# A change to a kernel

A Trainium2 kernel in raw Bass. Each change is traced through the code before it is run; then its result is given, and at the end why.

## The inputs

From the reference program:

~~~python
D_MODEL = 1024
BATCH = 1
SEQ = 512
DEPTH = 2
N_A_LAYERS = DEPTH // 2
N_B_LAYERS = DEPTH - N_A_LAYERS
GLA_HEADS = 4
GLA_DK = D_MODEL // 2 // GLA_HEADS
GLA_DV = D_MODEL // GLA_HEADS
GLA_GATE_RANK = 16
GLA_GATE_NORM = 16.0
GLA_CHUNK = 64
FOX_HEADS = 16
FOX_DH = D_MODEL // FOX_HEADS
FOX_BLOCK = 128
N_EXPERTS = 16
N_GROUPS = 4
EXPERTS_PER_GROUP = N_EXPERTS // N_GROUPS
TOP_K = 2
D_EXPERT = D_MODEL // 2
ALPHA = float((2 * DEPTH) ** 0.25)
BETA = float((8 * DEPTH) ** -0.25)
LN_EPS = 1e-5
RMS_EPS = 1e-6
kernel_name = "yoco_gla_fox_grouped_moe_deepnorm"
_drawn_inputs = setup_inputs
def setup_inputs(seed: int = 0) -> dict:
    key = jax.random.key(seed)
    ks = jax.random.split(key, 24)
    def nrm(k, shape, scale):
        return jax.random.normal(k, shape, jnp.float32) * scale
    HK = GLA_HEADS * GLA_DK
    HV = GLA_HEADS * GLA_DV
    FD = FOX_HEADS * FOX_DH
    s_in = D_MODEL ** -0.5
    x = nrm(ks[0], (BATCH, SEQ, D_MODEL), 1.0)
    gla_w_in = jnp.concatenate([
        nrm(ks[1], (N_A_LAYERS, D_MODEL, 2 * HK), s_in),
        nrm(ks[2], (N_A_LAYERS, D_MODEL, HV), s_in * BETA),
        nrm(ks[3], (N_A_LAYERS, D_MODEL, HV + GLA_GATE_RANK), s_in),
    ], axis=-1)
    gla_w_gk = nrm(ks[4], (N_A_LAYERS, GLA_GATE_RANK, HK), GLA_GATE_RANK ** -0.5)
    gla_b_gk = nrm(ks[5], (N_A_LAYERS, HK), 0.1)
    gla_norm_g = 1.0 + nrm(ks[6], (N_A_LAYERS, GLA_DV), 0.02)
    gla_w_out = nrm(ks[7], (N_A_LAYERS, HV, D_MODEL), (HV ** -0.5) * BETA)
    kv_w = jnp.concatenate([
        nrm(ks[8], (D_MODEL, FD), s_in),
        nrm(ks[9], (D_MODEL, FD), s_in * BETA),
        nrm(ks[10], (D_MODEL, FOX_HEADS), s_in),
    ], axis=-1)
    forget_bias = jax.random.uniform(ks[11], (FOX_HEADS,), jnp.float32, minval=1.0, maxval=4.0)
    fox_w_qg = nrm(ks[12], (N_B_LAYERS, D_MODEL, 2 * FD), s_in)
    fox_w_out = nrm(ks[13], (N_B_LAYERS, FD, D_MODEL), (FD ** -0.5) * BETA)
    router_w = nrm(ks[14], (D_MODEL, N_EXPERTS), s_in)
    router_bias = nrm(ks[15], (N_EXPERTS,), 0.01)
    moe_w_gate = nrm(ks[16], (DEPTH, N_EXPERTS, D_MODEL, D_EXPERT), s_in)
    moe_w_up = nrm(ks[17], (DEPTH, N_EXPERTS, D_MODEL, D_EXPERT), s_in)
    moe_w_down = nrm(ks[18], (DEPTH, N_EXPERTS, D_EXPERT, D_MODEL), (D_EXPERT ** -0.5) * BETA)
    ln_g = 1.0 + nrm(ks[19], (DEPTH, 2, D_MODEL), 0.02)
    ln_b = nrm(ks[20], (DEPTH, 2, D_MODEL), 0.02)
    return {"x": x, "gla_w_in": gla_w_in, "gla_w_gk": gla_w_gk, "gla_b_gk": gla_b_gk,
            "gla_norm_g": gla_norm_g, "gla_w_out": gla_w_out, "kv_w": kv_w,
            "forget_bias": forget_bias, "fox_w_qg": fox_w_qg, "fox_w_out": fox_w_out,
            "router_w": router_w, "router_bias": router_bias, "moe_w_gate": moe_w_gate,
            "moe_w_up": moe_w_up, "moe_w_down": moe_w_down, "ln_g": ln_g, "ln_b": ln_b}
def setup_inputs(seed=0):
    import zlib
    import numpy as np
    out = dict(_drawn_inputs(seed))
    spreads = {}
    factors = {'gla_norm_g': 2.938}
    for name, (base, spread) in spreads.items():
        noise = np.random.default_rng([zlib.crc32(name.encode()), seed]).standard_normal(out[name].shape)
        drawn = base * np.exp(spread * noise) if base else spread * noise
        out[name] = __import__('jax').numpy.asarray(drawn.astype(out[name].dtype))
    for name, factor in factors.items():
        out[name] = (out[name] * factor).astype(out[name].dtype)
    return out
~~~

## The kernel

This version passes the check below. Parts that the changes do not touch are left out, as marked.

~~~python
from contextlib import ExitStack
import concourse.bass as bass
from concourse import mybir
F32 = mybir.dt.float32
F32R = mybir.dt.float32r
BF16 = mybir.dt.bfloat16
I32 = mybir.dt.int32
U32 = mybir.dt.uint32
ALU = mybir.AluOpType
ACT = mybir.ActivationFunctionType
AX = mybir.AxisListType
P = 128
BANK = 512
class Steps:
    def __init__(self, sem):
        self.sem, self.n = sem, 0
    def mark(self, ins):
        self.n += 1
        ins.then_inc(self.sem, 1)
    def settle(self, eng):
        eng.wait_ge(self.sem, self.n)
def yoco_trunk(nc, x, gla_w_in, gla_w_gk, gla_b_gk, gla_norm_g, gla_w_out, kv_w, forget_bias, fox_w_qg,
               fox_w_out, router_w, router_bias, moe_w_gate, moe_w_up, moe_w_down, ln_g, ln_b, out):
    _, S, D = x.shape
    DEPTH, E, _, DE = moe_w_gate.shape
# ... lines 26 to 33 left out
    GROUPS = 4
    EPG = E // GROUPS
    T = S // P
    TABLES = 6
    K = D // P
    KE = DE // P
    CPT = P // CH
    ALPHA = float((2 * DEPTH) ** 0.25)
    LN_EPS, RMS_EPS, GATE_NORM = 1e-5, 1e-6, 16.0
    BIG = float(4 * S)
# ... lines 44 to 68 left out
    for e_ in range(E + 1):
        if e_ < E:
            turns += [("gate", e_), ("up", e_)]
        if e_ >= 1:
            turns.append(("down", e_ - 1))
    def half_of(kind, e, h):
        return 2 * turns.index((kind, e)) + h
# ... lines 76 to 78 left out
        L, p = (0, n) if n < fox0 else (1, n - fox0)
        return L, p, 2 * p % PAIRED, (2 * p + 1) % PAIRED
    def released_for(n, high):
        L, p, lo_slot, hi_slot = mix_piece(n)
# ... lines 83 to 86 left out
    with ctx:
        def sb(name, shape, dt=F32):
            return ctx.enter_context(nc.sbuf_tensor(name, shape, dt))
        def sem(name):
            return ctx.enter_context(nc.semaphore(name))
# ... lines 92 to 108 left out
        rw = sb("rw", [P, K, 2, E], F32R)
# ... lines 110 to 113 left out
        row_id = sb("row_id", [P, T])
# ... lines 115 to 129 left out
        ones_b = sb("ones_b", [P, P], BF16)
        picked_b = sb("picked_b", [P, T, E], BF16)
        ranks = sb("ranks", [P, T, E])
        ps = ctx.enter_context(nc.psum_tensor("ps", [P, 8, BANK], F32))
# ... lines 134 to 175 left out
        info = spare[:, 3 * BANK:3 * BANK + T * E * 4].rearrange("p (t e c) -> p t e c", t=T, c=4)
        rt = [at(14656 + 64 * n, T, E) for n in range(12)]
        rs = [at(14656 + 64 * 12 + 16 * n, T, GROUPS) for n in range(8)]
        rv = [at(14656 + 64 * 14 + 4 * n, T) for n in range(8)]
        total = at(14656 + 64 * 14 + 32, E)[0:1, :]
# ... lines 181 to 191 left out
        tp_done, tp_act, tp_dve = sem("tp_done"), sem("tp_act"), sem("tp_dve")
        proj_done = sem("proj_done")
        ev_act, ev_dve = sem("ev_act"), sem("ev_dve")
        dve_step, act_step, pool_step = sem("dve_step"), sem("act_step"), sem("pool_step")
        gr_done, gr_ev, z_done, z_min, z_abs, z_ln, gk_ready = (
            sem(n) for n in ("gr_done", "gr_ev", "z_done", "z_min", "z_abs", "z_ln", "gk_ready"))
        bc_done, bc_exp, decayed = sem("bc_done"), sem("bc_exp"), sem("decayed")
        kt_done, kt_ev, att_done, att_ev = sem("kt_done"), sem("kt_ev"), sem("att_done"), sem("att_ev")
        kv_done, st_done, o_done, o_ev, sq_done = (
            sem(n) for n in ("kv_done", "st_done", "o_done", "o_ev", "sq_done"))
        rms_in, rms_out, normed = sem("rms_in"), sem("rms_out"), sem("normed")
        gated = sem("gated")
        lnp_loaded = sem("lnp_loaded")
        ln_stats, ln_rstd, ln_ready = sem("ln_stats"), sem("ln_rstd"), sem("ln_ready")
        h_stored = sem("h_stored")
# ... lines 207 to 212 stand in the diff
        gathered = [sem("gathered0"), sem("gathered1")]
        scattered = [sem("scattered0"), sem("scattered1")]
        xt_done, xt_ev = sem("xt_done"), sem("xt_ev")
        silu_done, hid_done, y_ev = sem("silu_done"), sem("hid_done"), sem("y_ev")
        ht_done, ht_high, ht_ev, xt_high = (sem(n) for n in ("ht_done", "ht_high", "ht_ev", "xt_high"))
        c_copy, c_rank, c_hot, c_tbl, c_idx, c_gat, c_xt, c_xe = (
            sem("cold_" + n) for n in ("copy", "rank", "hot", "tbl", "idx", "gathered", "xt", "xt_ev"))
        c_gu, c_silu, c_hid, c_ht, c_he, c_y, c_ya, c_yd, c_sca = (
            sem("cold_" + n) for n in ("gate_up", "silu", "hid", "ht", "ht_ev", "y", "y_act", "y_dve", "scattered"))
        h_scaled, sums_begun = sem("h_scaled"), sem("sums_begun")
        sums_loaded = [sem(f"sums_loaded{n}") for n in range(T)]
        fl_done, fl_z, fl_ln, f_ready, cum_done, cum_ev, cum_stored = (
            sem(n) for n in ("fl_done", "fl_z", "fl_ln", "f_ready", "cum_done", "cum_ev", "cum_stored"))
        cum_put = [sem("cum_put0"), sem("cum_put1")]
        sc_done, sc_masked, sc_max, p_done, pt_done, pt_ev, pv_done, pv_ev = (
# ... lines 228 to 232 left out
        def plan(kind, piece, block, engine):
            units.append((kind, piece, block, engine))
# ... lines 235 to 269 left out
        TP_X, TP_MIX, TP_RT, TP_L0 = 0, [1, 4], [2, 5], 3
# ... lines 271 to 283 left out
        def _(sp):
# ... lines 285 to 310 left out
            def experts(L):
                for n in range(HALVES):
                    kind, e = turns[n // 2]
# ... lines 314 to 321 left out
                    w = {"gate": moe_w_gate, "up": moe_w_up, "down": moe_w_down}[kind]
# ... lines 323 to 338 left out
        def _(pool):
            own = Steps(pool_step)
# ... lines 341 to 345 left out
            def settle():
                pool.wait_ge(consts, n_const[0])
# ... lines 348 to 354 left out
            const(pool.iota(slot1[:, :], pattern=[[1, P]], base=1, channel_multiplier=0,
                            allow_small_or_imprecise_dtypes=True))
            const(pool.iota(iota_e[:, :], pattern=[[1, E]], base=0, channel_multiplier=0,
                            allow_small_or_imprecise_dtypes=True))
            const(pool.iota(row_id[:, :], pattern=[[P, T]], base=-int(BIG), channel_multiplier=1,
                            allow_small_or_imprecise_dtypes=True))
            settle()
# ... lines 362 to 372 left out
            settle()
# ... lines 374 to 388 left out
            def load_ln(N):
                L, which = divmod(N, 2)
                for m, w in enumerate((ln_g, ln_b)):
                    pool.dma_start(ln_p[:, m, :], w[L, which:which + 1, :].to_broadcast([P, D])
# ... lines 393 to 398 left out
            def scatter(src, rows, done):
                pool.sem_inc(moves, 1)
                pool.indirect_dma_start(out=sum_rows, out_offset=bass.IndirectOffsetOnAxis(ap=rows, axis=0),
                                        in_=src, in_offset=None, bounds_check=last_row, oob_is_err=False,
                                        compute_op=ALU.add).then_inc(done, 16)
# ... lines 404 to 483 left out
        def _(pe):
            def transpose_tile(turn, t, src):
                for kk in range(2):
                    if 4 * turn + t:
                        pe.wait_ge(tp_dve, 2 * (4 * turn + t) - 1 + kk)
# ... lines 489 to 498 left out
            def unit(u, frees=0):
                kind, piece, blk, _ = units[u]
# ... lines 501 to 507 left out
                for k in range(K):
                    if first and k % (K // CHUNKS) == 0:
                        pe.wait_ge(w_low, CHUNKS * piece + k // (K // CHUNKS) + 1)
                    if kind in ("qa", "ka", "qb", "kb"):
                        f = blk if kind in ("qa", "ka") else 2 * (blk[0] % 2) + blk[1]
# ... lines 513 to 523 left out
            def narrow(t, w):
                n = 2 * w.shape[3]
                for k in range(K):
                    for m, part in enumerate(hT_block(k, slice(t * P, (t + 1) * P))):
                        mm = pe.matmul(ps[:, 6, t * n:(t + 1) * n], part,
                                       w[:, k, :, :].rearrange("p a n -> p (a n)"),
                                       start=k == 0 and m == 0, stop=k == K - 1 and m == 1)
                return mm
            def tail(L):
                u0, src, _, _ = tails[L]
                for s in range(T):
                    unit(u0 + s, frees=1 if s == T - 1 else 0)
                for s in range(T + 1):
                    if s < T:
                        unit(u0 + T + s, frees=1 if s == T - 1 else 0)
                    if s >= 1:
                        pe.wait_ge(gated, 8 * L + T + s)
                        transpose_tile(TP_MIX[L], s - 1, src)
                for s in range(T + 2):
                    if s < T:
# ... lines 544 to 555 stand in the diff
                for t in range(T):
                    for s in range(t + 1):
                        before = upto_b if s == t else ones_b
# ... lines 559 to 565 stand in the diff
                if L == 0:
                    for s, n in ((c_tbl, 1), (c_xt, 2), (c_gu, 1), (c_ht, 1), (c_y, 1)):
                        pe.sem_inc(s, n)
                def table(e, hots):
                    for s in range(T):
                        mm = pe.matmul(ps[:, 7, 0:4], hots[:, s * P:(s + 1) * P],
                                       info[:, s, bass.ds(e, 1), :].rearrange("p e c -> p (e c)")
                                       if not isinstance(e, int) else info[:, s, e, :],
                                       start=s == 0, stop=s == T - 1)
                    return mm
                def turn_rows(src, done):
                    for kk in range(2):
                        for j in range(4):
                            mm = pe.transpose(ps[:, kk, j * P:(j + 1) * P],
                                              src[:, (4 * kk + j) * P:(4 * kk + j + 1) * P], ident[:, :])
                        mm.then_inc(done, 1)
# ... lines 582 to 585 left out
                def wide(o, left, kind, e):
                    for h in range(2):
                        n = half_of(kind, e, h)
                        pe.wait_ge(half_low, half_count(L, n))
                        _, high, low = (v.rearrange("p (k f) -> p k f", k=K // 2) for v in half_views(L, n))
                        for m in range(K // 2):
                            k = h * (K // 2) + m
                            rows = slice(k * P, (k + 1) * P)
                            mm = products(o, (left[:, 0, rows], left[:, 1, rows]), (high[:, m, :], low[:, m, :]), k)
                        mm.then_inc(half_used, 1)
                def down(e):
                    for h in range(2):
                        n = half_of("down", e, h)
                        pe.wait_ge(half_low, half_count(L, n))
                        _, high, low = (v.rearrange("p (k f) -> p k f", k=KE // 2) for v in half_views(L, n))
                        for m in range(KE // 2):
                            k = h * (KE // 2) + m
                            rows = slice(k * P, (k + 1) * P)
                            for b in range(2):
                                c = slice(b * BANK, (b + 1) * BANK)
# ... lines 606 to 611 stand in the diff
                    if e:
                        pe.wait_ge(tbl_ev, 2 * (E * L + e))
                    table(e, onehot[:, e % 2, :]).then_inc(tbl_done, 1)
                pe.wait_ge(gathered[0], 16 * (8 * L + 1))
                turn_rows(xg[:, 0, :], xt_done)
                for e in range(E + 1):
                    if e < E:
                        pe.wait_ge(xt_ev, 2 * (E * L + e + 1))
                        wide(ps[:, 2, :], xgT[:, e % 2, :, :], "gate", e)
                    if e + 1 < E:
                        pe.wait_ge(gathered[(e + 1) % 2], 16 * (8 * L + (e + 1) // 2 + 1))
                        turn_rows(xg[:, (e + 1) % 2, :], xt_done)
                    if e < E:
                        if e >= 1:
                            pe.wait_ge(hid_done, E * L + e)
                        wide(ps[:, 3, :], xgT[:, e % 2, :, :], "up", e)
# ... lines 628 to 692 left out
            pe.wait_ge(tp_dve, 2 * T)
# ... lines 694 to 763 left out
            for s in range(T + 1):
# ... lines 765 to 767 left out
                if s >= 1:
                    pe.wait_ge(tp_dve, 2 * (4 * TP_L0 + s))
                    mm = narrow(s - 1, gkf)
# ... lines 771 to 776 left out
            for t in range(T):
                for s in range(t + 1):
                    mm = pe.matmul(ps[0:H_B, 7, t * P:(t + 1) * P], f_log[:, s * H_B:(s + 1) * H_B],
                                   upto[:, :] if s == t else one[:, :].to_broadcast([P, P]),
# ... lines 781 to 828 left out
        def _(act):
            own = Steps(act_step)
# ... lines 831 to 836 left out
            act.dma_start(normg, gla_norm_g.to_broadcast([P, DV])).then_inc(par_loaded, 16)
            act.dma_start(raw[1], router_w.rearrange("(k p) n -> p k n", p=P)).then_inc(par_loaded, 16)
            act.dma_start(rbias[:, :], router_bias.rearrange("(a e) -> a e", a=1).to_broadcast([P, E])
                          ).then_inc(par_loaded, 16)
            act.dma_start(fbias[:, :], forget_bias.rearrange("(a e) -> a e", a=1).to_broadcast([P, H_B])
                          ).then_inc(par_loaded, 16)
            act.dma_start(raw[2], kv_w[:, 2 * D:].rearrange("(k p) n -> p k n", p=P)).then_inc(par_loaded, 16)
            def split_narrow(m):
# ... lines 845 to 847 left out
                act.copy((gkf, rw, gkf)[m][:, :, 0, :], raw[m]).then_inc(par_high, 1)
            def split(n, chunks=range(CHUNKS)):
                L, p, lo_slot, _ = mix_piece(n)
                for q in chunks:
# ... lines 852 to 856 left out
                    act.copy(high, w).then_inc(w_high, 1)
            def take_tile(turn, t):
                for kk in range(2):
                    act.wait_ge(tp_done, 8 * turn + 2 * t + kk + 1)
                    act.copy(hT_hi[:, 4 * kk:4 * kk + 4, t * P:(t + 1) * P],
                             ps[:, kk, :].rearrange("p (k n) -> p k n", k=4)).then_inc(tp_act, 1)
            def take(u):
                kind, _, blk, engine = units[u]
# ... lines 865 to 868 left out
                if kind == "qa":
                    ins = act.copy(q_a[:, blk, :], src)
                elif kind == "va":
                    ins = act.copy(mix[:, blk[1], blk[0] * BANK:(blk[0] + 1) * BANK], src)
                elif kind == "vb":
                    ins = act.copy(v_b[:, blk[1], blk[0] * BANK:(blk[0] + 1) * BANK], src)
                elif kind == "qb":
# ... lines 876 to 878 left out
                    own.mark(act.mul(qa[0:DH, c % 2, 2 * f, :], ps[0:DH, 2 + u % 4, :], float(DH) ** -0.5))
                    ins = act.mul(qa[0:DH, c % 2, 2 * f + 1, :], ps[DH:P, 2 + u % 4, :], float(DH) ** -0.5)
                ins.then_inc(ev_act, 1)
            def tail(L):
                u0, _, gate, func = tails[L]
                out_piece = units[u0 + 8][1]
                def gate_unit(m):
                    u = u0 + m
                    act.wait_ge(proj_done, u + 1)
                    if m >= 2:
                        act.wait_ge(gated, 8 * L + m - 1)
                    act.activation(gate[:, m % 2, :], ps[:, 2 + u % 4, :], func).then_inc(ev_act, 1)
                for m in range(T):
                    gate_unit(m)
                split(out_piece)
                for s in range(T + 1):
                    if s < T:
                        gate_unit(T + s)
                    if s >= 1:
                        take_tile(TP_MIX[L], s - 1)
                split(out_piece + 1)
                high_half(L, 0)
                high_half(L, 1)
                for t in range(T):
                    take_tile(TP_RT[L], t)
# ... lines 904 to 909 stand in the diff
                    act.wait_ge(half_used, half_count(L, n - HIGH_HALVES))
                elif n >= 4:
                    act.wait_ge(rt_logits, L + 1)
                elif n >= 2:
                    act.wait_ge(w_free, before_moe[L])
                w, high, _ = half_views(L, n)
                act.copy(high, w).then_inc(half_high, 1)
            def experts(L):
                if L == 0:
                    for s, n in ((c_xe, 2), (c_silu, 1), (c_ya, 1)):
                        act.sem_inc(s, n)
                def take_rows(e):
                    for kk in range(2):
                        act.wait_ge(xt_done, 2 * (E * L + e) + kk + 1)
# ... lines 924 to 929 stand in the diff
                for t in range(T):
                    act.wait_ge(h_scaled, T * L + t + 1)
                    act.dma_start(sum_rows[t * P:(t + 1) * P, :], H[:, t, :]).then_inc(sums_begun, 16)
                take_rows(0)
                for e in range(E + 1):
                    if e >= 1:
                        high_half(L, half_of("down", e - 1, 0))
                        high_half(L, half_of("down", e - 1, 1))
                    if e + 1 < E:
                        take_rows(e + 1)
                    if e < E:
                        act.wait_ge(half_used, half_count(L, half_of("gate", e, 1)))
                        if e >= 1:
# ... lines 943 to 949 stand in the diff
                        act.wait_ge(half_used, half_count(L, half_of("down", e - 1, 1)))
                        if e >= 3:
                            act.wait_ge(scattered[(e - 1) % 2], 16 * (8 * L + (e - 1) // 2))
                        for b in range(2):
                            act.copy(yb[:, (e - 1) % 2, b * BANK:(b + 1) * BANK], ps[:, 4 + b, :]).then_inc(y_ev, 1)
                    if e < E:
                        act.wait_ge(ht_done, E * L + e + 1)
                        act.copy(hidT[:, 0, :], ps[:, 6, :]).then_inc(ht_high, 1)
                act.wait_ge(counted, L + 1)
                most = act.value_load(counts[0:1, E:E + 1], min_val=0, max_val=S)
                with act.If(most > P):
                    with act.Fori(0, E) as e:
                        n_rows = act.value_load(counts[0:1, bass.ds(e, 1)], min_val=0, max_val=S)
                        with act.If(n_rows > P):
                            before = act.value_load(parts[0:1, bass.ds(e, 1)], min_val=0, max_val=6 * E + 1)
# ... lines 965 to 968 left out
                            with act.Fori(0, 3) as m:
                                c = before + m
                                for kk in range(2):
                                    act.wait_ge(c_xt, c * 2 + kk + 1)
                                    act.copy(cxgT[:, kk * BANK:(kk + 1) * BANK], ps[:, kk, :]).then_inc(c_xe, 1)
# ... lines 974 to 978 left out
                                act.copy(cyb[:, 0:BANK], ps[:, 4, :]).then_inc(c_ya, 1)
# ... lines 980 to 1001 left out
            for t in range(T):
                act.wait_ge(z_abs, t + 1)
                own.mark(act.activation(z_t[:, t, :], z_t[:, t, :], ACT.Exp, scale=-1.0))
            for t in range(T):
                own.settle(act)
# ... lines 1007 to 1043 left out
            own.mark(act.activation(f_tmp, f_tmp, ACT.Abs))
            own.settle(act)
            own.mark(act.activation(f_tmp, f_tmp, ACT.Exp, scale=-1.0))
            own.settle(act)
# ... lines 1048 to 1071 left out
        def _(dve):
            own = Steps(dve_step)
            def do(ins):
                own.mark(ins)
                own.settle(dve)
            def split_narrow(m):
                w = (gkf, rw, gkf)[m]
                dve.wait_ge(par_high, m + 1)
                dve.tensor_tensor(w[:, :, 1, :], narrow_raw[:, m, :].rearrange("p (k n) -> p k n", k=K),
                                  w[:, :, 0, :].bitcast(F32), ALU.subtract).then_inc(par_low, 1)
            def split(n, chunks=range(CHUNKS)):
                for q in chunks:
                    dve.wait_ge(w_high, CHUNKS * n + q + 1)
                    w, high, low = split_chunk(n, q)
                    dve.tensor_tensor(low, w, high.bitcast(F32), ALU.subtract).then_inc(w_low, 1)
            def low_half(L, n):
                dve.wait_ge(half_high, half_count(L, n))
                w, high, low = half_views(L, n)
                dve.tensor_tensor(low, w, high.bitcast(F32), ALU.subtract).then_inc(half_low, 1)
            def take_tile(turn, t):
                for kk in range(2):
                    dve.wait_ge(tp_act, 2 * (4 * turn + t) + kk + 1)
                    block = slice(4 * kk, 4 * kk + 4), slice(t * P, (t + 1) * P)
                    dve.tensor_tensor(hT_lo[:, block[0], block[1]], ps[:, kk, :].rearrange("p (k n) -> p k n", k=4),
                                      hT_hi[:, block[0], block[1]].bitcast(F32), ALU.subtract).then_inc(tp_dve, 1)
            def take(u):
                kind, _, blk, engine = units[u]
# ... lines 1099 to 1102 left out
                if kind == "ka":
                    ins = dve.tensor_copy(k_a[:, blk, :], src)
                elif kind == "va":
                    ins = dve.tensor_copy(mix[:, blk[1], blk[0] * BANK:(blk[0] + 1) * BANK], src)
                elif kind == "vb":
                    ins = dve.tensor_copy(v_b[:, blk[1], blk[0] * BANK:(blk[0] + 1) * BANK], src)
                elif kind == "kb":
# ... lines 1110 to 1112 left out
                    own.mark(dve.tensor_copy(ka[0:DH, c % 2, 2 * f, :], ps[0:DH, 2 + u % 4, :]))
                    ins = dve.tensor_copy(ka[0:DH, c % 2, 2 * f + 1, :], ps[DH:P, 2 + u % 4, :])
                ins.then_inc(ev_dve, 1)
            def statistics(N, t):
                for p in range(2):
                    own.mark(dve.bn_stats(ln_bn[:, t, p, :], H[:, t, p * BANK:(p + 1) * BANK]))
                own.settle(dve)
                do(dve.bn_aggr(ln_mv[:, t, :], ln_bn[:, t, :, :].rearrange("p a b -> p (a b)")))
                dve.tensor_scalar(ln_r[:, t, 0:1], ln_mv[:, t, 1:2], LN_EPS, None, ALU.add).then_inc(ln_stats, 1)
            def centre(N, t):
                dve.wait_ge(lnp_loaded, 32 * (N + 1))
                do(dve.scalar_tensor_tensor(out=H[:, t, :], in0=H[:, t, :], scalar=ln_mv[:, t, 0:1],
                                            in1=ln_p[:, 0, :], op0=ALU.subtract, op1=ALU.mult))
            def scale(N, t):
                dve.wait_ge(ln_rstd, N * T + t + 1)
                dve.scalar_tensor_tensor(out=H[:, t, :], in0=H[:, t, :], scalar=ln_r[:, t, 1:2],
                                         in1=ln_p[:, 1, :], op0=ALU.mult, op1=ALU.add).then_inc(ln_ready, 1)
            def tail(L):
                u0, src, gate, _ = tails[L]
                out_piece = units[u0 + 8][1]
                def gate_heads(m):
# ... lines 1134 to 1136 left out
                    dve.tensor_tensor(v, v, gate[:, m % 2, :], ALU.mult).then_inc(gated, 1)
# ... lines 1138 to 1146 left out
                def add(t):
                    for p in range(2):
# ... lines 1149 to 1151 left out
                        dve.scalar_tensor_tensor(out=hp, in0=hp, scalar=ALPHA, in1=ps[:, 2 + u % 4, :],
                                                 op0=ALU.mult, op1=ALU.add).then_inc(ev_dve, 1)
                    dve.wait_ge(*taken(u0 + 8 + 2 * t + 1))
                for s in range(T + 1):
                    if s < T:
                        add(s)
# ... lines 1158 to 1160 left out
                    if s >= 1:
                        take_tile(TP_RT[L], s - 1)
                    if 1 <= s <= 2:
                        low_half(L, s - 1)
            def router(L):
                def over_e(v):
                    return v.unsqueeze(2).to_broadcast([P, T, E])
                def each_t(v, n):
                    return v.unsqueeze(1).to_broadcast([P, T, n])
                halves = ps[:, 6, 0:2 * T * E].rearrange("p (t a e) -> p t a e", t=T, a=2)
                logits = rt[11]
                dve.wait_ge(rt_logits, L + 1)
                do(dve.tensor_copy(logits, halves[:, :, 1, :]))
                do(dve.tensor_tensor(logits, halves[:, :, 0, :], logits, ALU.add))
                do(dve.tensor_reduce(rv[0], logits, AX.X, ALU.max))
                dve.tensor_tensor(rt[0], logits, over_e(rv[0]), ALU.subtract).then_inc(rt_in, 1)
                dve.wait_ge(rt_exp, L + 1)
                do(dve.tensor_reduce(rv[1], rt[1], AX.X, ALU.add))
                do(dve.reciprocal(rv[2], rv[1]))
                scores, sel = rt[2], rt[3]
                do(dve.tensor_tensor(scores, rt[1], over_e(rv[2]), ALU.mult))
                do(dve.tensor_tensor(sel, scores, each_t(rbias[:, :], E), ALU.add))
                pair = sel.rearrange("p t (g a b) -> p (t g) a b", g=GROUPS, a=2)
                big = rt[4].rearrange("p t e -> p (t e)")[:, 0:2 * T * GROUPS].rearrange("p (n a) -> p n a", a=2)
                small = rt[5].rearrange("p t e -> p (t e)")[:, 0:2 * T * GROUPS].rearrange("p (n a) -> p n a", a=2)
                own.mark(dve.tensor_tensor(big, pair[:, :, :, 0], pair[:, :, :, 1], ALU.max))
                do(dve.tensor_tensor(small, pair[:, :, :, 0], pair[:, :, :, 1], ALU.min))
                flat = [v.rearrange("p t g -> p (t g)") for v in rs]
                own.mark(dve.tensor_tensor(flat[0], big[:, :, 0], big[:, :, 1], ALU.max))
                own.mark(dve.tensor_tensor(flat[1], big[:, :, 0], big[:, :, 1], ALU.min))
                do(dve.tensor_tensor(flat[2], small[:, :, 0], small[:, :, 1], ALU.max))
                do(dve.tensor_tensor(flat[1], flat[1], flat[2], ALU.max))
                do(dve.tensor_tensor(rs[3], rs[0], rs[1], ALU.add))
                def first_largest(v, iota, n, hit, key, most, low):
                    def wide(a):
# ... lines 1196 to 1212 stand in the diff
                dve.tensor_tensor(picked_b[:, :, :], rt[5], rt[7], ALU.add).then_inc(rt_picked, 1)
                do(dve.tensor_tensor(rt[8], rt[5], rt[7], ALU.add))
# ... lines 1215 to 1232 stand in the diff
                    do(dve.memset(scan[:, :, :], 0.0))
                    do(dve.memset(scan[:, 1, 0:1], 1.0))
                else:
                    do(dve.tensor_copy(scan[:, 1, 0:1], scan[:, 0, E + 7:E + 8]))
                    do(dve.memset(scan[:, :, 1:8], 0.0))
                    do(dve.memset(scan[:, 0, 0:1], 0.0))
                do(dve.tensor_scalar(scan[:, 0, 8:], total[:, :], float(P), 3.0, ALU.is_gt, ALU.mult))
                do(dve.tensor_copy(part3[:, :], scan[:, 0, 8:]))
                for m, d in enumerate((1, 2, 4, 8)):
                    a, b = scan[:, m % 2, :], scan[:, 1 - m % 2, :]
                    if m == 0:
                        do(dve.tensor_copy(carry[:, :], scan[:, 1, 0:1]))
                        do(dve.memset(scan[:, 1, 0:1], 0.0))
                    do(dve.tensor_tensor(b[:, 8:], a[:, 8:], a[:, 8 - d:8 - d + E], ALU.add))
                do(dve.tensor_scalar(scan[:, 0, 8:], scan[:, 0, 8:], carry[:, 0:1], None, ALU.add))
                dve.tensor_tensor(parts[:, :], scan[:, 0, 8:], part3[:, :], ALU.subtract).then_inc(counted, 1)
                dve.wait_ge(counted, L + 1)
            def experts(L):
                if L == 0:
                    for s, n in ((c_copy, 1), (c_rank, 1), (c_hot, 1), (c_idx, 2), (c_hid, 1), (c_he, 1), (c_yd, 1)):
                        dve.sem_inc(s, n)
                def take_table(rows, gate, done):
                    dve.tensor_scalar(rows, ps[:, 7, 0:2], BIG, None, ALU.add).then_inc(done, 1)
                    dve.tensor_reduce(gate, ps[:, 7, 2:4], AX.X, ALU.add).then_inc(done, 1)
                def take_rows(e):
                    for kk in range(2):
                        c = slice(kk * BANK, (kk + 1) * BANK)
                        dve.wait_ge(xt_high, 2 * (E * L + e) + kk + 1)
                        dve.tensor_tensor(xgT[:, e % 2, 1, c], ps[:, kk, :], xgT[:, e % 2, 0, c].bitcast(F32),
                                          ALU.subtract).then_inc(xt_ev, 1)
                for e in range(2):
                    one_hots4(dve, e, onehot[:, e, :], hot, ranks, slot1)
                for e in range(3):
                    dve.wait_ge(tbl_done, E * L + e + 1)
# ... lines 1267 to 1277 stand in the diff
                    if e + 3 < E:
                        dve.wait_ge(tbl_done, E * L + e + 2)
                        one_hots4(dve, e + 3, onehot[:, (e + 3) % 2, :], hot, ranks, slot1)
                    if e >= 1:
# ... lines 1282 to 1289 stand in the diff
                        dve.wait_ge(tbl_ev, 2 * (E * L + e + 1))
                        dve.wait_ge(ht_done, E * L + e)
                        dve.scalar_tensor_tensor(out=hid, in0=silu, scalar=tokg[:, e % TABLES:e % TABLES + 1],
                                                 in1=ps[:, 3, :], op0=ALU.mult, op1=ALU.mult).then_inc(hid_done, 1)
                    if e + 1 < E:
                        low_half(L, half_of("up", e + 1, 0))
                        low_half(L, half_of("up", e + 1, 1))
                    if e < E:
                        dve.wait_ge(ht_high, E * L + e + 1)
                        dve.tensor_tensor(hidT[:, 1, :], ps[:, 6, :], hidT[:, 0, :].bitcast(F32),
                                          ALU.subtract).then_inc(ht_ev, 1)
                    if e + 3 < E:
                        dve.wait_ge(tbl_done, E * L + e + 4)
                        if e >= 3:
# ... lines 1304 to 1309 stand in the diff
                        n_rows = dve.value_load(counts[0:1, bass.ds(e, 1)], min_val=0, max_val=S)
                        with dve.If(n_rows > P):
                            before = dve.value_load(parts[0:1, bass.ds(e, 1)], min_val=0, max_val=6 * E + 1)
                            dve.tensor_copy(cold_rank[:, :].unsqueeze(2), ranks[:, :, bass.ds(e, 1)]
                                            ).then_inc(c_copy, 3)
                            with dve.Fori(0, 3) as m:
                                c = before + m
                                dve.wait_ge(c_copy, before + 3)
                                dve.wait_ge(c_hot, c)
                                dve.tensor_scalar(cold_rank[:, :], cold_rank[:, :], -float(P), None,
                                                  ALU.add).then_inc(c_rank, 1)
                                dve.wait_ge(c_rank, c + 1)
                                for s in range(T - 1):
                                    dve.tensor_scalar(coneh[:, s * P:(s + 1) * P], slot1[:, :],
                                                      cold_rank[:, s:s + 1], None, ALU.is_equal)
                                s = T - 1
# ... lines 1326 to 1332 left out
                                dve.scalar_tensor_tensor(out=chid, in0=csilu, scalar=cold_gate[:, 0:1], in1=ps[:, 3, :],
                                                         op0=ALU.mult, op1=ALU.mult).then_inc(c_hid, 1)
# ... lines 1335 to 1359 left out
            own.mark(dve.tensor_copy(upto_b[:, :], upto[:, :]))
            own.mark(dve.tensor_copy(ones_b[:, :], one[:, :].to_broadcast([P, P])))
# ... lines 1362 to 1380 left out
            for t in range(T):
                dve.wait_ge(z_ln, t + 1)
                dve.tensor_tensor(gk[:, t, :], gk[:, t, :], z_t[:, t, :], ALU.subtract).then_inc(gk_ready, 1)
# ... lines 1384 to 1388 left out
            def decay(h):
                b = h % 2
                dve.wait_ge(bc_exp, 6 * (h + 1))
                dve.scalar_tensor_tensor(out=q_a[:, h, :], in0=q_a[:, h, :], scalar=float(DK) ** -0.5,
                                         in1=e_bc[:, b, :], op0=ALU.mult, op1=ALU.mult).then_inc(decayed, 1)
                for v in (k_inv, k_end):
                    dve.tensor_tensor(v[:, b, :], v[:, b, :], k_a[:, h, :], ALU.mult).then_inc(decayed, 1)
# ... lines 1396 to 1400 left out
            for h in range(H_A):
# ... lines 1402 to 1405 left out
                mask = chunk_sums[:, 0:P].bitcast(U32).unsqueeze(1).to_broadcast([P, T, P])
                dve.copy_predicated(att, mask, ps[:, 3, :].rearrange("p (t n) -> p t n", t=T)).then_inc(att_ev, 1)
                for n in range(2 * T - 1):
# ... lines 1409 to 1414 left out
                    else:
                        dve.wait_ge(st_done, 7 * h + n)
                        last = n * CH + CH - 1
                        dve.scalar_tensor_tensor(out=states[:, n + 1, :], in0=states[:, n, :],
                                                 scalar=e_bc[:, b, last:last + 1], in1=kv,
                                                 op0=ALU.mult, op1=ALU.add).then_inc(st_done, 1)
# ... lines 1421 to 1427 left out
            dve.tensor_scalar(ssq, ssq, 1.0 / DV, RMS_EPS, ALU.mult, ALU.add).then_inc(rms_in, 1)
            dve.wait_ge(rms_out, 1)
            for t in range(T):
                for h in range(H_A):
                    v = mix[:, t, h * DV:(h + 1) * DV]
                    own.mark(dve.scalar_tensor_tensor(out=v, in0=v, scalar=rms[:, t * H_A + h:t * H_A + h + 1],
                                                      in1=normg, op0=ALU.mult, op1=ALU.mult))
            own.settle(dve)
# ... lines 1436 to 1443 left out
            do(dve.tensor_tensor(f3, halves[:, :, 1, :], fbias[:, :].unsqueeze(1).to_broadcast([P, T, H_B]), ALU.add))
            do(dve.tensor_tensor(f3, halves[:, :, 0, :], f3, ALU.add))
            dve.tensor_scalar(f_log, f_tmp, 0.0, None, ALU.min).then_inc(fl_z, 1)
            dve.wait_ge(fl_ln, 1)
            dve.tensor_tensor(f_log, f_log, f_tmp, ALU.subtract).then_inc(f_ready, 1)
# ... lines 1449 to 1454 left out
            dve.tensor_scalar(cumT[0:H_B, 1, :], ps[0:H_B, 7, :], -1.0, None, ALU.mult).then_inc(cum_ev, 1)
            def values_out(g):
                hd, i = divmod(g, T)
                dve.wait_ge(pv_done, g + 1)
                dve.tensor_scalar(o_b[:, i, hd * DH:(hd + 1) * DH], ps[:, 4 + g % 2, 0:DH], rinv[:, g:g + 1],
                                  None, ALU.mult).then_inc(pv_ev, 1)
            for c in range(4):
                for m in range(4):
                    take(U_QUARTERS + 4 * c + m)
                for r in range(16 + 3):
# ... lines 1465 to 1467 left out
                    if r < 16:
# ... lines 1469 to 1471 left out
                        dve.tensor_tensor(diag, diag, causal[:, :], ALU.add).then_inc(sc_masked, 1)
# ... lines 1473 to 1475 left out
                    if 2 <= r <= 17:
                        g, i = 16 * c + r - 2, (r - 2) % T
                        dve.wait_ge(pt_done, g + 1)
                        own.mark(dve.reciprocal(rinv[:, g:g + 1], rsum[:, g:g + 1]))
# ... lines 1480 to 1483 left out
                    if r >= 3:
                        own.settle(dve)
                        values_out(16 * c + r - 3)
            own.settle(dve)
# ... lines 1488 to 1490 left out
def one_hots4(dve, e, dst, done, ranks, slot1):
    T = ranks.shape[1]
    for s in range(T):
        ins = dve.tensor_scalar(dst[:, s * P:(s + 1) * P], slot1[:, :], ranks[:, s, e:e + 1], None, ALU.is_equal)
# ... lines 1495 to 1498 left out
def kernel(**inputs):
# ... lines 1500 to 1505 left out
    for name in _INS:
        a = _np.ascontiguousarray(inputs[name])
        arrays[f"in_{name}_dram"] = a
        args.append(nc.dram_tensor(f"in_{name}_dram", a.shape, _mybir.dt.from_np(a.dtype), kind="ExternalInput").ap())
    for i, (shape, dtype) in enumerate(_OUTS):
        dt = _mybir.dt.from_np(_np.dtype(dtype))
        args.append(nc.dram_tensor(f"out_{i}_dram", shape, dt, kind="ExternalOutput").ap())
# ... lines 1513 to 1515 left out
~~~

## The check

Each version is built for the chip and then run in the instruction-level simulator with its race detector on. The run must end, and the outputs must be finite and agree with the reference within bounds. A version can fail by a data race, a semaphore race, a deadlock, NaN or inf, wrong values, a read of memory that it has not written, or a refusal by the build. The simulator fills memory that was never written with NaN and refuses most reads of bytes that still belong to an earlier tile.

## Change 1, to the kernel above

~~~diff
--- before.py
+++ after.py
@@ -207,6 +207,7 @@
         counted = sem("counted")
         rt_logits, rt_in, rt_exp, rt_picked, rt_ranks, rt_ready = (
             sem(n) for n in ("rt_logits", "rt_in", "rt_exp", "rt_picked", "rt_ranks", "rt_ready"))
+        rt_info, rt_total = sem("rt_info"), sem("rt_total")
         pads_clear = sem("pads_clear")
         moves = sem("moves")
         hot, tbl_done, tbl_ev = sem("hot"), sem("tbl_done"), sem("tbl_ev")
@@ -544,12 +545,12 @@
                         pe.wait_ge(tp_dve, 2 * (4 * TP_MIX[L] + s + 1))
                         unit(u0 + 8 + 2 * s)
                         unit(u0 + 9 + 2 * s, frees=2 if s == T - 1 else 0)
+                    if s >= 2:
+                        pe.wait_ge(tp_dve, 2 * (4 * TP_RT[L] + s - 1))
+                        mm = narrow(s - 2, rw)
                     if 1 <= s <= T:
                         pe.wait_ge(ln_ready, 2 * L * T + s)
                         transpose_tile(TP_RT[L], s - 1, H)
-                    if s >= 2:
-                        pe.wait_ge(tp_dve, 2 * (4 * TP_RT[L] + s - 1))
-                        mm = narrow(s - 2, rw)
                 mm.then_inc(rt_logits, 1)
             def router(L):
                 pe.wait_ge(rt_picked, L + 1)
@@ -559,7 +560,7 @@
                         pe.matmul(ps[:, 6, t * E:(t + 1) * E], before[:, :], picked_b[:, s, :],
                                   start=s == 0, stop=s == t)
                 for s in range(T):
-                    mm = pe.matmul(ps[:, 6, T * E:(T + 1) * E], ones_b[:, :], picked_b[:, s, :],
+                    mm = pe.matmul(ps[:, 5, 0:E], ones_b[:, :], picked_b[:, s, :],
                                    start=s == 0, stop=s == T - 1)
                 mm.then_inc(rt_ranks, 1)
             def experts(L):
@@ -606,6 +607,7 @@
                                 mm = products(ps[:, 4 + b, :], (hidT[:, 0, rows], hidT[:, 1, rows]),
                                               (high[:, m, c], low[:, m, c]), k, KE)
                         mm.then_inc(half_used, 1)
+                pe.wait_ge(rt_info, 2 * (L + 1))
                 pe.wait_ge(rt_ready, L + 1)
                 for e in range(3):
                     pe.wait_ge(hot, E * L + e + 1)
@@ -904,6 +906,11 @@
             def router(L):
                 act.wait_ge(rt_in, L + 1)
                 act.activation(rt[1], rt[0], ACT.Exp).then_inc(rt_exp, 1)
+                for m in range(2):
+                    act.copy(info[:, :, 0:E, m], row_id[:, :].unsqueeze(2).to_broadcast([P, T, E])
+                             ).then_inc(rt_info, 1)
+                act.wait_ge(rt_ranks, L + 1)
+                act.copy(total[:, :], ps[0:1, 5, 0:E]).then_inc(rt_total, 1)
             def high_half(L, n):
                 act.wait_ge(half_loaded[n % RAW_HALVES], 16 * (HALVES // RAW_HALVES * L + n // RAW_HALVES + 1))
                 if n >= HIGH_HALVES:
@@ -924,6 +931,8 @@
                         act.copy(xgT[:, e % 2, 0, kk * BANK:(kk + 1) * BANK], ps[:, kk, :]).then_inc(xt_high, 1)
                 high_half(L, 2)
                 high_half(L, 3)
+                high_half(L, 4)
+                high_half(L, 5)
                 act.wait_ge(h_stored, 64 * (L + 1))
                 for t in range(T):
                     act.mul(H[:, t, :], H[:, t, :], ALPHA).then_inc(h_scaled, 1)
@@ -943,7 +952,7 @@
                             act.wait_ge(hid_done, E * L + e)
                         act.activation(silu, ps[:, 2, :], ACT.Silu).then_inc(silu_done, 1)
                     if e + 1 < E:
-                        for kind in ("gate", "up"):
+                        for kind in ("gate", "up") if e >= 1 else ("up",):
                             high_half(L, half_of(kind, e + 1, 0))
                             high_half(L, half_of(kind, e + 1, 1))
                     if e >= 1:
@@ -1196,17 +1205,15 @@
                         return a.unsqueeze(2).to_broadcast([P, T, n])
                     do(dve.tensor_reduce(most, v, AX.X, ALU.max))
                     do(dve.tensor_tensor(hit, v, wide(most), ALU.is_equal))
-                    do(dve.tensor_scalar(hit, hit, -float(n), None, ALU.mult))
-                    do(dve.tensor_tensor(key, hit, each_t(iota, n), ALU.add))
+                    do(dve.scalar_tensor_tensor(out=key, in0=hit, scalar=-float(n), in1=each_t(iota, n),
+                                                op0=ALU.mult, op1=ALU.add))
                     do(dve.tensor_reduce(low, key, AX.X, ALU.min))
                     do(dve.tensor_tensor(hit, key, wide(low), ALU.is_equal))
                 first_largest(rs[3], iota_e[:, 0:GROUPS], GROUPS, rs[4], rs[5], rv[3], rv[4])
-                in_group = rs[4].unsqueeze(3).to_broadcast([P, T, GROUPS, EPG])
                 four = [v.rearrange("p t (g e) -> p t g e", g=GROUPS) for v in rt]
                 do(dve.tensor_scalar(rs[5], rs[4], -LOW, LOW, ALU.mult, ALU.add))
                 outside = rs[5].unsqueeze(3).to_broadcast([P, T, GROUPS, EPG])
-                do(dve.tensor_tensor(four[4], four[3], in_group, ALU.mult))
-                do(dve.tensor_tensor(four[4], four[4], outside, ALU.add))
+                do(dve.tensor_tensor(four[4], four[3], outside, ALU.add))
                 first_largest(rt[4], iota_e[:, :], E, rt[5], rt[6], rv[3], rv[4])
                 do(dve.scalar_tensor_tensor(out=rt[4], in0=rt[5], scalar=LOW, in1=rt[4], op0=ALU.mult, op1=ALU.add))
                 first_largest(rt[4], iota_e[:, :], E, rt[7], rt[6], rv[3], rv[4])
@@ -1215,18 +1222,16 @@
                 do(dve.tensor_tensor(rt[9], scores, rt[8], ALU.mult))
                 do(dve.tensor_reduce(rv[5], rt[9], AX.X, ALU.add))
                 do(dve.reciprocal(rv[6], rv[5]))
-                own.mark(dve.tensor_copy(info[:, :, 0:E, 0], over_e(row_id[:, :])))
-                own.mark(dve.tensor_copy(info[:, :, 0:E, 1], over_e(row_id[:, :])))
                 do(dve.tensor_tensor(rt[10], rt[9], over_e(rv[6]), ALU.mult))
+                dve.wait_ge(rt_ranks, L + 1)
+                own.mark(dve.tensor_tensor(ranks[:, :, 0:E], ps[:, 6, 0:T * E].rearrange("p (t e) -> p t e", t=T),
+                                           rt[8], ALU.mult))
                 do(dve.tensor_copy(info[:, :, 0:E, 2], rt[10]))
-                do(dve.tensor_tensor(info[:, :, 0:E, 3], rt[10], info[:, :, 0:E, 2].bitcast(F32), ALU.subtract))
-                dve.wait_ge(rt_ranks, L + 1)
-                do(dve.tensor_tensor(ranks[:, :, 0:E], ps[:, 6, 0:T * E].rearrange("p (t e) -> p t e", t=T),
-                                     rt[8], ALU.mult))
-                own.mark(dve.tensor_copy(total[:, :], ps[0:1, 6, T * E:(T + 1) * E]))
-                dve.tensor_copy(rv[7], rv[6]).then_inc(rt_ready, 1)
-                dve.wait_ge(rt_ready, L + 1)
+                dve.tensor_tensor(info[:, :, 0:E, 3], rt[10], info[:, :, 0:E, 2].bitcast(F32), ALU.subtract
+                                  ).then_inc(rt_ready, 1)
+                own.settle(dve)
             def count_parts(L):
+                dve.wait_ge(rt_total, L + 1)
                 own.mark(dve.tensor_copy(counts[:, 0:E], total[:, :]))
                 own.mark(dve.tensor_reduce(counts[:, E:E + 1], total[:, :], AX.X, ALU.max))
                 if L == 0:
@@ -1267,11 +1272,11 @@
                     take_table(tokv[:, e, :], tokg[:, e:e + 1], tbl_ev)
                     if e == 0:
                         one_hots4(dve, 2, onehot[:, 0, :], hot, ranks, slot1)
-                    if e == 1:
-                        count_parts(L)
                 low_half(L, 2)
                 low_half(L, 3)
                 take_rows(0)
+                low_half(L, 4)
+                low_half(L, 5)
                 for e in range(E + 1):
                     if e >= 1:
                         low_half(L, half_of("down", e - 1, 0))
@@ -1282,8 +1287,9 @@
                         low_half(L, half_of("down", e - 1, 1))
                     if e + 1 < E:
                         take_rows(e + 1)
-                        low_half(L, half_of("gate", e + 1, 0))
-                        low_half(L, half_of("gate", e + 1, 1))
+                        if e >= 1:
+                            low_half(L, half_of("gate", e + 1, 0))
+                            low_half(L, half_of("gate", e + 1, 1))
                     if e < E:
                         dve.wait_ge(silu_done, E * L + e + 1)
                         dve.wait_ge(half_used, half_count(L, half_of("up", e, 1)))
@@ -1304,6 +1310,8 @@
                             dve.wait_ge(scattered[(e - 3) % 2], 16 * (8 * L + (e - 3) // 2 + 1))
                         m = (e + 3) % TABLES
                         take_table(tokv[:, m, :], tokg[:, m:m + 1], tbl_ev)
+                    if e == 3:
+                        count_parts(L)
                 most = dve.value_load(counts[0:1, E:E + 1], min_val=0, max_val=S)
                 with dve.If(most > P):
                     with dve.Fori(0, E) as e:
~~~

### Trace

1. Hunks in order.
 - Two semaphores, `rt_info` and `rt_total`.
 - PE tail: `narrow(s - 2, rw)` (bank 6) moves before `transpose_tile(TP_RT[L], s - 1, H)` (banks 0, 1).
 - PE router: expert totals go to bank 5, columns 0:16, instead of bank 6.
 - PE experts: new wait `rt_info >= 2*(L+1)`.
 - ACT router: writes `info[..., 0:2]` and `total`.
 - ACT experts: halves 4 and 5 converted early; "gate" dropped at e = 0.
 - DVE `first_largest`: two operations fused.
 - DVE group mask: the multiply by `in_group` removed.
 - DVE router end: info copies and total copy leave, ranks move up, `rt_ready` moves to the last info write.
 - `count_parts` waits `rt_total` and runs at main-loop e = 3.
 - DVE `low_half` 4 and 5 moved early.

2. Tail order. T = 512/128 = 4. Could `narrow` wait for a transpose not yet issued? At s = 2 it needs tile 0, transposed at s = 1. DVE takes it at its own s = 1, after `add(1)`, whose units PE issued at s = 1. At s = 5 only `narrow(3)` runs, on tile 3 transposed at s = 4, and `mm` is then the last group. While `narrow(s-2)` reads columns of tile s-2, the takes for tile s-1 write other columns. The count 2*(4*TP_RT+s-1) is unchanged. No cycle.

3. Bank 5 before the totals. Tail units use `ps[:, 2 + u % 4, :]`, so bank 5 held projections. Their reader is `add(t)` on DVE, which precedes `rt_picked` on the same queue, and `add` ends with `dve.wait_ge(*taken(...))`. PE waits `rt_picked` before the router matmuls. ACT's earlier gate reads are released through `gated` and the later units. The group is start at s = 0, stop at s = 3, alone in its bank; the Trainium skill's PSUM page says a `first_mm` clears bits over the whole bank, and nothing else accumulates there.

4. Bank 5 after the totals. ACT reads `ps[0:1, 5, 0:E]` after `rt_ranks >= L+1`, while DVE reads bank 6: different banks, so no collision by the PSUM page's rule. The next bank 5 writer is `down(0)`, output `ps[:, 4 + b, :]`. Is the read ordered before it? `down(0)` waits `half_low` for halves 8 and 9; DVE produces those after `half_high`, which ACT increments after later instructions in its queue than the copy. The same page calls ScalarE's queue strict FIFO. The chain holds.

5. `info` by ACT. It writes channels 0 and 1, DVE channels 2 and 3: disjoint words at stride 4. `row_id` is written by Pool's iota; DVE read it in the passing code under its own ordering, and ACT arrives after `rt_in` from DVE, so that ordering carries over. Values run from -2048 to -1537, integers copied to the same dtype as before. Two increments per layer meet waits of 2 and 4. PE waits both `rt_info` and `rt_ready` before `table`. At L = 1, ACT's write follows `rt_in` = 2, which follows PE's `rt_logits`, hence the end of layer 0's tables. Earlier tenants of `spare` sit in omitted lines; the printed chain through `rt_in` covers DVE's, ACT's own and PE's earlier work.

6. DVE router end. `ranks` is marked, then `do(info 2)` settles both it and the copy. The last operation increments `rt_ready` and is not marked, but only PE reads channel 3. `one_hots4` reads `ranks` after it settled. PE reuses bank 6 only after `rt_ready` and more, so after the ranks read. `rv[7]` loses its writer; no printed reader is left.

7. `first_largest`. Old: hit becomes -n*hit, then key = hit + iota. New: key = hit*(-n) + iota in one instruction. A hit at 3 among 16 gives -13, a non-hit 3 gives 3, so the minimum is the first hit. `hit` now keeps 0/1 but is rewritten by `key == low`. Operands are `[P,T,n]` in SBUF, with a broadcast in1 as the removed add had.

8. Group mask. `outside` = -LOW*hit + LOW: 0 inside, LOW outside. Inside, sel + 0 equals the old sel*1 + 0. Outside, LOW + sel replaces LOW. The scores are softmax values plus a bias of about 0.01, so with LOW well below them the maximum stays in the group; four members remain for two picks, and the second pass lowers the first pick by LOW. LOW's value is omitted, but the old code needed the same separation to mask the first pick. Weights use `scores`, not the masked values. Same choice.

9. Halves 4 and 5. `turns` is gate0, up0, gate1, up1, down0, so 4 and 5 are gate1. ACT order becomes 2,3,4,5,6,7,8,9; DVE likewise 2,3,(take_rows 0),4,5,6,7,8,9. The counts keep their order, and e = 0 drops "gate" on both engines, so none is done twice. The `if/else` inside the `for` is a legal conditional expression.
 Could ACT block before `take_rows(0)`? `high_half` for n = 4 waits the load and `rt_logits`, unless `HIGH_HALVES` is at most 4. That constant is omitted. The `n >= 4` branch under the first test shows it exceeds 4, and halves are converted in pairs, which fits 6 or more. The waits of the loads of 4 and 5 are left out; the lows 0 to 3 come on DVE before its `take_rows(0)`. Nothing circular appears.
 Does the target collide with router temporaries still in use on DVE? The guard `rt_logits` names PE's reads of the transposed activations as the former tenant, and that wait remains. The layout of `half_views` is omitted.

10. `count_parts` at e = 3. It reads `total`, written by ACT, after `rt_total >= L+1`. `total` spans 15584 to 15600 of the arena, beyond `rv` (15552 to 15584). Whether an expert buffer covers those words during trips 0 to 3 is not printed. ACT and DVE both use `counted` only after the main loop, so delaying it starves no printed wait; Pool's and PE's waits on it are omitted. At L = 1, ACT's overwrite of `total` follows `rt_ranks` = 2, long after layer 0's read.

11. Weighing. Each printed hazard closes. The riskiest new access is ACT's bank 5 read against `down(0)`, closed by `half_high` to `half_low` in queue order. Residual doubt lies in the omitted layout around `total` and halves 4 and 5. The forecast is a pass.

Verdict before the run: it passes the check (chance of passing: 80 in 100).

### Result

The version passed the check. It also gave the right result on a Trainium2 chip.

## Why change 1 passed

A near version failed with a data race:

~~~text
PsumBankConflict: PSUM bank conflict (core 0): DVE READ(ps) and the earlier Activation READ(ps) both use PSUM bank 6, partitions 0-31, and nothing orders them: the earlier instruction is Activation instruction #141 and engine DVE is only synchronized with Activation instructions through #138.
Prior Instruction I-8210 : ACT TensorCopy wait:S[rt_ranks]>=1 out=[dt.float32@arena_set+15584:[[18624, 1], [1, 16]]] in=[dt.float32@ps_set+3136:[[4096, 1], [1, 16]]]  update:S[rt_total]++1
[cut]
~~~

From that version to this one:

~~~diff
--- before.py
+++ after.py
@@ -561,5 +561,5 @@
                                   start=s == 0, stop=s == t)
                 for s in range(T):
-                    mm = pe.matmul(ps[:, 6, T * E:(T + 1) * E], ones_b[:, :], picked_b[:, s, :],
+                    mm = pe.matmul(ps[:, 5, 0:E], ones_b[:, :], picked_b[:, s, :],
                                    start=s == 0, stop=s == T - 1)
                 mm.then_inc(rt_ranks, 1)
@@ -911,5 +911,5 @@
                              ).then_inc(rt_info, 1)
                 act.wait_ge(rt_ranks, L + 1)
-                act.copy(total[:, :], ps[0:1, 6, T * E:(T + 1) * E]).then_inc(rt_total, 1)
+                act.copy(total[:, :], ps[0:1, 5, 0:E]).then_inc(rt_total, 1)
             def high_half(L, n):
                 act.wait_ge(half_loaded[n % RAW_HALVES], 16 * (HALVES // RAW_HALVES * L + n // RAW_HALVES + 1))
~~~

The riskiest place is the expert totals. The change moves their evacuation to ACT, `act.copy(total[:, :], ps[0:1, 5, 0:E])`, while DVE, released by the same `rt_ranks`, reads bank 6 for `ranks`. Nothing orders those two reads. They are safe only because the matmul now writes `ps[:, 5, 0:E]`.

The near version kept the totals in bank 6. Its message names the ACT TensorCopy that waits `S[rt_ranks]>=1` and updates `rt_total`. Its source offset 3136 is bank 6, column 64, that is `T * E`. The other side is a DVE read of bank 6, likely the `ranks` operation, since DVE waits `rt_total` only in `count_parts`. The columns are disjoint and both accesses are reads, yet the PSUM skill page counts two engines on one bank and quadrant as a collision, reads against reads included. That rule and the message agree.

In the kernel before the change, DVE made both reads itself, so one queue protected them.

Bank 5 is free. DVE's `add` read the tail's results before `rt_picked`, for which PE waits. The next printed expert writer, `down(0)`, waits `half_low`, which follows `half_high` increments that ACT issues after its copy.

The trace in hindsight. Step 4 decided it: "ACT reads `ps[0:1, 5, 0:E]` after `rt_ranks >= L+1`, while DVE reads bank 6: different banks". The near version's message confirms that this separation is needed.

One clause of step 10 is false: DVE does not use `counted` only after the main loop, since `count_parts`, now at e = 3, ends with `dve.wait_ge(counted, L + 1)`. That wait is met by DVE's own increment just before it, so the step's conclusion stands. Recounted: `total` starts at 14656 + 64*14 + 32 = 15584, the message's offset, and ends at 15600; the `rt_info` waits are 2 and 4; halves 4 and 5 are gate of expert 1, and 8 and 9 down of expert 0.

Steps 5, 8, 9 and 10 rested partly on left-out lines: earlier tenants of `spare`, the value of `LOW`, `HIGH_HALVES` and the half layout, and whatever shares the words of `total`. The pass, in the simulator and on the chip, showed no fault from these.

To carry over. When a PSUM evacuation moves to another engine, check whether the old engine still reads the same bank and quadrant under the same semaphore; disjoint columns and read-only access do not make the pair safe.
